# A change to a kernel

A Trainium2 kernel in raw Bass. Each change is traced through the code before it is run; then its result is given, and at the end why.

## The inputs

From the reference program:

~~~python
D_MODEL = 1024
BATCH = 1
SEQ = 256
DEPTH = 1
CHUNK = 64
SG_BLOCK = 128
A_WIDTH = 1024
A_GROUPS = 8
A_GROUP_DIM = A_WIDTH // A_GROUPS
B_WIDTH = 1024
B_GROUPS = 8
CONV_WIDTH = 3
D_FF = 4 * D_MODEL
N_BRANCHES = 2
EPS = 1e-6
IN_COLS = 2 * A_WIDTH + 3 * B_WIDTH + N_BRANCHES * D_MODEL
DEPTH_2 = 2
Q_BLOCK = 128
ROPE_THETA = 500000.0
NORM_EPS = 1e-6
N_MIXERS = 2
DA_HEADS = 8
DA_HEAD_DIM = D_MODEL // (2 * DA_HEADS)
DA_ROT = DA_HEAD_DIM // 4
MLA_HEADS = 16
MLA_Q_RANK = 384
MLA_KV_RANK = 256
MLA_NOPE = 64
MLA_ROPE = 32
MLA_V = 64
FFN_HIDDEN = 2816
N_DA_LAYERS = (DEPTH_2 + N_MIXERS - 1) // N_MIXERS
N_MLA_LAYERS = DEPTH_2 // N_MIXERS
_drawn_inputs = setup_inputs
def setup_inputs(seed=0):
    out = dict(first_inputs(seed))
    for name, value in second_inputs(seed + 1).items():
        if name != "x":
            out[name + "_2"] = value
    return out
def setup_inputs(seed=0):
    import zlib
    import numpy as np
    out = dict(_drawn_inputs(seed))
    spreads = {}
    factors = {'b_gate': 8.0,
     'attn_norm_g_2': 5.714,
     'ffn_norm_g_2': 7.228,
     'da_lam_q1_2': 8.0,
     'da_lam_k1_2': 3.233,
     'da_lam_q2_2': 2.768,
     'da_subln_g_2': 7.923,
     'mla_q_norm_g_2': 25.026,
     'mla_kv_norm_g_2': 30.852,
     'ffn_conv_b_2': 6.789,
     'final_norm_g_2': 32.211}
    for name, (base, spread) in spreads.items():
        noise = np.random.default_rng([zlib.crc32(name.encode()), seed]).standard_normal(out[name].shape)
        drawn = base * np.exp(spread * noise) if base else spread * noise
        out[name] = __import__('jax').numpy.asarray(drawn.astype(out[name].dtype))
    for name, factor in factors.items():
        out[name] = (out[name] * factor).astype(out[name].dtype)
    return out
~~~

## The kernel

This version passes the check below. Parts that the changes do not touch are left out, as marked.

~~~python
from contextlib import ExitStack
import concourse.bass as bass
from concourse import mybir
import numpy as np
ALU = mybir.AluOpType
ACT = mybir.ActivationFunctionType
AX = mybir.AxisListType
F32 = mybir.dt.float32
F32R = mybir.dt.float32r
P = 128
SEQ = 256
TT = SEQ // P
D = 1024
KT = D // P
# ... lines 15 to 18 left out
D_FF = 4 * D
FFN = 2816
FB = FFN // P
DA_HEADS, DA_DIM = 8, 64
DA_ROT = DA_DIM // 4
LAMBDA_INIT = 0.2
MLA_HEADS, NOPE, ROPE, MLA_V = 16, 64, 32, 64
Q_RANK, KV_RANK = 384, 256
HEAD = NOPE + ROPE
THETA = 500000.0
RING = 4
RAW = 2
LEAD = 2
SLOT = 2048
# ... lines 33 to 39 stand in the diff
    COL[_name] = _at
    _at += _rows
VEC0_ROWS = _at
CONV_ROWS = 2 * FB
VEC_TILES = [VEC0_ROWS] + 4 * [2 * CONV_ROWS]
VEC_AT = [sum(VEC_TILES[:k]) for k in range(6)]
# ... lines 46 to 55 left out
N_UQ = N_UKV + 2
N_WO2 = N_UQ + 8
N_FFN1 = N_WO2 + 4
N_END = N_FFN1 + 2 * FB
# ... lines 60 to 64 left out
def uses(n, bank=None):
    bank = bank_of(n) if bank is None else bank
# ... lines 67 to 74 left out
    n0 = gated_stage(n)
# ... lines 76 to 83 left out
    return next((n0 for n0 in (N_FFN0, N_FFN1) if n0 <= n < n0 + 2 * FB), None)
def raw_slot(n):
    n0 = gated_stage(n)
    return n % RAW if n0 is None else n % RAW + RAW * ((n - n0) % 4 // 2)
def loads(n):
    n0 = gated_stage(n)
# ... lines 90 to 96 left out
def constants():
    ident = np.eye(P, dtype=np.float32)
    rots, tables = [], []
    for rot, starts in ((DA_ROT, (0, DA_DIM)), (ROPE, (NOPE,))):
        half = rot // 2
# ... lines 102 to 117 left out
MIX, FF, QKV, FFN0, MLA, FFN1, FINAL = range(7)
SQUARES = [4, 4, 5, 4, 4, 4, 4]
SUMS = [1, 1, 2, 1, 1, 1, 1]
class Steps:
    def __init__(self, eng, sem):
        self.eng, self.sem, self.start, self.base, self.n = eng, sem, 0, 0, 0
    def mark(self, ins):
        ins.then_inc(self.sem, 1)
        self.n += 1
        return self.base + self.n
    def wait(self, value):
        self.eng.wait_ge(self.sem, value)
# ... lines 130 to 137 left out
def build(nc, a, out):
    ctx = ExitStack()
    with ctx:
        def sb(name, shape, dt=F32, scope=ctx):
            return scope.enter_context(nc.sbuf_tensor(name, shape, dt))
        def sem(name):
            return ctx.enter_context(nc.semaphore(name))
        raw = sb("raw", [P, RAW, SLOT])
        whl = sb("whl", [P, RING, 2, SLOT], F32R)
        xT = sb("xT", [P, KT, SEQ])
        hT = sb("hT", [P, KT, 2, SEQ], F32R)
        hf = sb("hf", [P, KT, SEQ])
        lat = sb("lat", [P, 5, 2, SEQ], F32R)
        zT = lat[:, 0:4, :, :].rearrange("p (a b) h s -> p a b h s", a=2)
        const = sb("const", [P, CONST_COLS])
        ident = const[:, 0:P]
        rot_da, rot_mla = const[:, P:2 * P], const[:, 2 * P:3 * P]
        cos_da, sin_da, cos_mla, sin_mla = [const[:, 3 * P + SEQ * k:3 * P + SEQ * (k + 1)] for k in range(4)]
        ones = {w: sb(f"ones_{w}", [P, P]) for w in (D, Q_RANK, KV_RANK)}
        vcol = sb("vcol", [P, VEC_COLS])
        subln = sb("subln", [P, 1])
        ss = sb("ss", [P, 2, SEQ])
        std = sb("std", [P, 2, SEQ])
        rstd = sb("rstd", [P, 2, SEQ])
        t_act = sb("t_act", [P, 2, 2, SEQ])
        t_dve = sb("t_dve", [P, 2, 2, SEQ])
        conv_in = sb("conv_in", [P, 2, 2, SEQ + 2])
# ... lines 165 to 170 stand in the diff
        both_g = sb("both_g", [P, KT])
        scaled = sb("scaled", [P, SEQ])
        r_tok = sb("r_tok", [P, 2 * TT])
        base_m = ExitStack()
        mT = sb("mT", [P, KT, 2, SEQ], F32R, base_m)
        base_m.close()
        base_one = ExitStack()
        mixed = hf
        vtok = sb("vtok", [P, TT, D], F32, base_one)
        wsT = sb("wsT", [P, A_GROUPS, P], F32, base_one)
        bsb = sb("bsb", [P, A_GROUPS, P], F32, base_one)
        aT = sb("aT", [P, KT, 2, SEQ], F32R, base_one)
        cT = sb("cT", [P, KT, 2, SEQ], F32R, base_one)
        base_one.close()
        base_start = ExitStack()
        sb("pad", [P, TT * D + 2 * A_GROUPS * P], F32, base_start)
# ... lines 187 to 189 left out
        x_rows = sb("x_rows", [P, TT, D], F32, base_start)
        base_start.close()
        base_two = ExitStack()
        k_sb = sb("k_sb", [P, MLA_HEADS, SEQ], F32, base_two)
        q_sb = sb("q_sb", [P, MLA_HEADS, SEQ], F32, base_two)
        v_sb = sb("v_sb", [P, TT, D], F32, base_two)
        prob = sb("prob", [P, 2, 2, 3 * P], F32, base_two)
        attn = sb("attn", [P, 2, 3 * P], F32, base_two)
        attnT = sb("attnT", [P, 3 * P], F32, base_two)
        stat = sb("stat", [P, 4, 16], F32, base_two)
        ostat = sb("ostat", [P, 3, 16], F32, base_two)
# ... lines 201 to 209 stand in the diff
        landed = [sem(f"landed{s}") for s in range(2 * RAW)]
        hi_ready = sem("hi_ready")
        lo_ready = sem("lo_ready")
        chunk_used = sem("chunk_used")
        bank_free = [sem(f"bank_free{b}") for b in range(RING)]
        x_landed, ws_landed, vec_landed, const_landed, bsb_landed, lam_landed = [
            sem(s) for s in ("x_landed", "ws_landed", "vec_landed", "const_landed", "bsb_landed", "lam_landed")]
        x_turned, x_read = sem("x_turned"), sem("x_read")
        vec_turned, vec_read = sem("vec_turned"), sem("vec_read")
        ws_turned, ws_read = sem("ws_turned"), sem("ws_read")
        const_set = sem("const_set")
        lam_sum, lam_exp = sem("lam_sum"), sem("lam_exp")
        dve_step, act_step = sem("dve_step"), sem("act_step")
        sq_ready = sem("sq_ready")
        x_ready = sem("x_ready")
        ss_ready, mean_ready, std_ready = sem("ss_ready"), sem("mean_ready"), sem("std_ready")
        hf_ready, h_hi, h_ready = sem("hf_ready"), sem("h_hi"), sem("h_ready")
        final_g_ready = sem("final_g_ready")
        r_ready, r_turned, r_read = sem("r_ready"), sem("r_turned"), sem("r_read")
        v_sq, v_std, v_norm = sem("v_sq"), sem("v_std"), sem("v_norm")
        mix_done, mix_read = sem("mix_done"), sem("mix_read")
        a_f, a_hi, a_ready = sem("a_f"), sem("a_hi"), sem("a_ready")
        c_hi, c_ready = sem("c_hi"), sem("c_ready")
        m_f, m_hi, m_ready = sem("m_f"), sem("m_hi"), sem("m_ready")
        ffs = [{k: sem(f"{k}{l}") for k in ("up_read", "conv_b", "conv_g", "silu", "z_f", "z_hi", "z_ready", "sum_done",
                                     "x_done")}
               for l in range(3)]
        rot_done, rope_done = sem("rot_done"), sem("rope_done")
        score_done, neg_max, prob_ready, attn_ready = [
            sem(s) for s in ("score_done", "neg_max", "prob_ready", "attn_ready")]
        turn_done, turn_read, pv_done, o_ready = [sem(s) for s in ("turn_done", "turn_read", "pv_done", "o_ready")]
        osq_ready, ostd_ready, of_ready, o_turned, o_hi, om_ready = [
            sem(s) for s in ("osq_ready", "ostd_ready", "of_ready", "o_turned", "o_hi", "om_ready")]
        lat_sq, lat_mean, lat_std, lat_hi, lat_ready = [
# ... lines 244 to 250 stand in the diff
        block = ctx.enter_context(nc.Block())
        LATENTS = ((4,), (3, 2), (0, 1))
        K0 = DA_HEADS
        def score_banks(h):
            return bank[0:2] if h == DA_HEADS - 1 else up
        def column(name, k0):
            return lambda kt: vcol[:, COL[name] + k0 + kt:COL[name] + k0 + kt + 1]
        def latent_gain(k):
            return column("mla_q_norm_g_2", 0)(k) if k < 3 else column("mla_kv_norm_g_2", -3)(k)
        def late_z(l, j, units):
            return int(l > 0 and isinstance(j, int) and j >= units - 2)
# ... lines 262 to 265 left out
        def _(sp):
# ... lines 267 to 274 left out
            def load(n, src, i=0):
                _, kts, cols = src.shape
# ... lines 277 to 279 left out
                sp.dma_start(dst, src).then_inc(landed[raw_slot(n)], 16)
            def slot_free(n, i=0):
                if not isinstance(i, int):
                    sp.wait_ge(lo_ready, i * RING + (n - (RAW if gated_stage(n) is None else 2 * RAW) + 1))
                elif raw_before(n) is not None:
                    sp.wait_ge(lo_ready, raw_before(n) + 1)
                if n in (N_FFN0 + RAW, N_FFN1 + RAW):
                    sp.wait_ge(chunk_used, n - RAW - 3)
            sp.dma_start(x_rows[:], a["x"][0].rearrange("(t p) d -> p t d", p=P)).then_inc(x_landed, 16)
            sp.dma_start(const[:], a["constants"]).then_inc(const_landed, 16)
            load(0, w_in[:, :, IN_V:IN_V + PAIR])
            load(1, w_in[:, :, IN_V + PAIR:IN_V + 2 * PAIR])
            for name, rows in VEC_ROWS:
# ... lines 293 to 299 left out
                sp.dma_start(vec_rows[COL[name]:COL[name] + rows, 0, :], src).then_inc(vec_landed, 16)
            for l in range(2):
                taps = a["ffn_conv_w_2"][l].rearrange("k (r c) -> (k r) c", c=P)
                bias = a["ffn_conv_b_2"][l].rearrange("(r c) -> r c", c=P)
                for dst, src in ((vec_rows[0:2 * CONV_ROWS, 1 + 2 * l, :], taps[0:2 * CONV_ROWS, :]),
                                 (vec_rows[0:CONV_ROWS, 2 + 2 * l, :], taps[2 * CONV_ROWS:, :]),
                                 (vec_rows[CONV_ROWS:2 * CONV_ROWS, 2 + 2 * l, :], bias)):
                    sp.dma_start(dst, src).then_inc(vec_landed, 16)
            sp.dma_start(ws_rows[:], a["w_s"][0].rearrange("g i j -> i g j")).then_inc(ws_landed, 16)
            sp.dma_start(bsb[:], a["b_s"].broadcast_to([P, A_GROUPS, P])).then_inc(bsb_landed, 16)
            for j, name in enumerate(("da_lam_q1_2", "da_lam_k1_2", "da_lam_q2_2", "da_lam_k2_2")):
                sp.dma_start(lam_rows[:, j, :], a[name].broadcast_to([P, DA_DIM])).then_inc(lam_landed, 16)
# ... lines 312 to 340 left out
            def load_gated_up(w, n, j, i=0):
                dst = landing(n).rearrange("p (t h c) -> p t h c", h=2, c=P)
                slot_free(n, i)
                for h in range(2):
                    sp.dma_start(dst[:, :, h, :], w[:, :, h, bass.ds(j * P, P)]).then_inc(landed[raw_slot(n)], 16)
# ... lines 346 to 349 left out
            for j in range(4):
                for s in range(3):
                    load(N_DA + 3 * j + s, w_qkv[:, :, s * D + j * PAIR:s * D + (j + 1) * PAIR])
            load_square(N_WO, w_o)
            for l, n0 in ((0, N_FFN0), (1, N_FFN1)):
                if l == 1:
                    load(N_MLA, w_mla[:, :, 2 * PAIR:])
                    load(N_MLA + 1, w_mla[:, :, PAIR:2 * PAIR])
                    load(N_MLA + 2, w_mla[:, :, 0:PAIR])
                    for c in range(2):
                        load(N_UKV + c, w_ukv[:, :, c * D:(c + 1) * D])
# ... lines 361 to 374 stand in the diff
            def weight(n, part, cols, kt, c0, m):
                return whl[:, n % RING, part, kt * cols + c0:kt * cols + c0 + m]
            def hi_lo(act, kt):
                return act[:, kt, 0, :], act[:, kt, 1, :]
            def columns(dst, n, cols, kt, c0, m, act, start, stop):
                hi, lo = act
                mm(dst, weight(n, 0, cols, kt, c0, m), hi, start=start, stop=False, skip_group_check=True)
                mm(dst, weight(n, 0, cols, kt, c0, m), lo, start=False, stop=False, skip_group_check=True)
                return mm(dst, weight(n, 1, cols, kt, c0, m), hi, start=False, stop=stop, skip_group_check=True)
            def tokens(dst, n, w_hi, w_lo, act, t, start, stop):
                hi, lo = act[0][:, t * P:(t + 1) * P], act[1][:, t * P:(t + 1) * P]
                mm(dst, hi, w_hi, start=start, stop=False, skip_group_check=True)
                mm(dst, hi, w_lo, start=False, stop=False, skip_group_check=True)
                return mm(dst, lo, w_hi, start=False, stop=stop, skip_group_check=True)
            def take(n, i=0):
                pe.wait_ge(lo_ready, i * RING + (n + 1))
# ... lines 391 to 393 left out
            def project(n, src, i=0, cols=PAIR, blocks=((0, P), (P, P)), kts=KT, first=None, half=None):
# ... lines 395 to 404 left out
                if half in (None, 1):
                    last.then_inc(chunk_used, 1)
            def project_tokens(n, src, first=None, half=None):
# ... lines 408 to 416 left out
                if half in (None, 1):
                    last.then_inc(chunk_used, 1)
            def h_tile(k):
                return lambda kt: pe.wait_ge(h_ready, KT * k + kt + 1)
            def mean(k, half=0):
                pe.wait_ge(ss_ready, sum(SUMS[:k]) + half + 1)
                if k in (MIX, FINAL):
                    mm(px[:, 0, :], ones[D][:], ss[:, 0, :], start=True, stop=False)
                    mm(px[:, 0, :], ones[D][:], ss[:, 1, :], start=False, stop=False)
                    pe.wait_ge(sq_ready, sum(SQUARES[:k + 1]))
                    mm(px[:, 0, :], ones[D][:], sq[2][:, 0, :], start=False, stop=False)
                    last = mm(px[:, 0, :], ones[D][:], sq[2][:, 1, :], start=False, stop=True)
                else:
                    last = mm(px[:, half, :], ones[D][:], ss[:, half, :], start=True, stop=True)
                last.then_inc(mean_ready, 1)
# ... lines 432 to 466 left out
            def mix_tokens():
                pe.wait_ge(v_norm, TT)
# ... lines 469 to 493 left out
            def ffn(l, n0, units, kts, k):
                f = ffs[l]
                def up_unit(j, m, q, i=0, first=None):
                    n = n0 + m
                    pe.wait_ge(lo_ready, i * RING + (n + 1))
                    if not (isinstance(j, int) and j < 2):
                        pe.wait_ge(f["up_read"], j - 1)
                    order = [(b, kt) for b in range(2) for kt in range(KT)]
                    if first is not None:
                        order.sort(key=lambda at: at[1])
                    for b, kt in order:
                        if first is not None and b == 0:
                            first(kt)
# ... lines 507 to 513 stand in the diff
                    begin = isinstance(j, int) and j == 0
                    end = isinstance(j, int) and j == units - 1
                    for blk in range(KT):
                        for kt in range(kts):
                            z = zT[:, q, kt + late_z(l, j, units), :, :]
                            last = columns(bank[blk // 2][:, blk % 2, :], n, D, kt, blk * P, P,
                                           (z[:, 0, :], z[:, 1, :]),
                                           begin and kt == 0 and blk % 2 == 0, end and kt == kts - 1)
                        if end and blk % 2 == 1 and blk < KT - 1:
                            last.then_inc(f["sum_done"], 1)
                    last.then_inc(chunk_used, 1)
                up_unit(0, 0, 0, first=h_tile(k))
# ... lines 526 to 531 stand in the diff
                up_unit(4, 6, 0)
                with pe.Fori(1, units // 2 - 2) as i:
                    down_unit(i * 2, 3, 0, i)
                    up_unit(i * 2 + 3, 4, 1, i)
                    down_unit(i * 2 + 1, 5, 1, i)
                    up_unit(i * 2 + 4, 6, 0, i)
                if l == 0:
                    down_unit(units - 4, 2 * units - 5, 0)
                    up_unit(units - 1, 2 * units - 4, 1)
                else:
                    up_unit(units - 1, 2 * units - 5, 1)
                    down_unit(units - 4, 2 * units - 4, 0)
                for j in range(units - 3, units):
                    down_unit(j, down_chunk(j, units), j % 2)
# ... lines 546 to 561 left out
            def weigh(h, g, width):
                pe.wait_ge(turn_read, g + 1)
                cols = slice(h * width, (h + 1) * width)
# ... lines 565 to 567 left out
                mm(two, attnT[:, 2 * P:], v_sb[:, 1, cols], start=False, stop=True).then_inc(pv_done, 1)
# ... lines 569 to 666 left out
            pe.wait_ge(bank_free[N_MLA % RING], uses(N_MLA) + 1)
            mm(py[0:HEAD, 0, :], rot_mla[0:HEAD, 0:HEAD], hf[0:HEAD, 5, :], start=True, stop=True).then_inc(kpe_rot, 1)
            pe.wait_ge(lat_ready, 2)
            for c in range(2):
                n = N_UKV + c
                pe.wait_ge(lo_ready, n + 1)
# ... lines 673 to 686 left out
                for t in range(TT):
# ... lines 688 to 691 left out
                    for kt in range(2):
                        w_hi, w_lo = [whl[:, n % RING, part, kt * D:(kt + 1) * D].rearrange(
# ... lines 694 to 697 left out
                    else:
                        last.then_inc(chunk_used, 1)
# ... lines 700 to 726 left out
            for c in range(12):
# ... lines 728 to 743 left out
                    mla_scores(s_one + 1)
                if wt:
                    mla_turn(w_one + 1)
                if ot:
                    mla_outputs(c - 4)
                if wt:
# ... lines 750 to 764 stand in the diff
            fn = nc.scalar.activation
            def split_hi(n, i=0):
                if isinstance(i, int):
                    n, i = n + i * RING, 0
                if n >= N_END:
                    return
                slot, w = n % RING, chunk_words(n)
                act.wait_ge(landed[raw_slot(n)], i * landed_per_pass(n) + landed_count(n))
                if not (isinstance(i, int) and n + i * RING < RING):
                    act.wait_ge(chunk_used, i * RING + (n - RING + 1))
                fn(whl[:, slot, 0, 0:w], landing(n)[:, 0:w], ACT.Copy).then_inc(hi_ready, 1)
            def squares(k, pair_ready):
                fn(eps[:, 1:2], eps[:, 0:1], ACT.Sqrt)
                for c in range(4):
                    pair_ready(c)
                    fn(ss[:] if c == 0 else sq[c - 1], xT[:, 2 * c:2 * c + 2, :],
                       ACT.Square).then_inc(sq_ready, 1)
            def deviation(k, half=0):
                if k not in (MIX, FINAL) and half == 0:
                    fn(eps[:, 1:2], eps[:, 0:1], ACT.Sqrt)
                act.wait_ge(mean_ready, sum(SUMS[:k]) + half + 1)
                both = k == QKV and half == 0
                fn(std[:, half, :], px[:, half, :], ACT.Sqrt,
                   bias=eps[:, 2:3] if both else eps[:, 0:1]).then_inc(std_ready, 1)
            def round_h():
                for kt in range(KT):
                    act.wait_ge(hf_ready, kt + 1)
                    fn(hT[:, kt, 0, :], hf[:, kt, :], ACT.Copy).then_inc(h_hi, 1)
            def round_x(c, gain):
                for kt in (2 * c, 2 * c + 1):
                    fn(hT[:, kt, 0, :], xT[:, kt, :], ACT.Identity, scale=gain(kt)).then_inc(h_hi, 1)
            def square_x(c):
                fn(hf[:, 2 * c:2 * c + 2, :], xT[:, 2 * c:2 * c + 2, :], ACT.Square).then_inc(sq_ready, 1)
# ... lines 798 to 801 left out
            def free_wait(n, i=0):
                act.wait_ge(chunk_used, i * RING + (n + 1))
            act.wait_ge(const_set, 1)
            split_hi(0)
            squares(0, lambda c: act.wait_ge(x_read, c + 1))
# ... lines 807 to 812 left out
            fn(lam[:, 2:4], lam[:, 0:2], ACT.Exp).then_inc(lam_exp, 1)
            for c in range(4):
# ... lines 815 to 817 left out
                fn(vtok[:, :, c * PAIR:(c + 1) * PAIR], bank[c][:], ACT.Gelu).then_inc(bank_free[c], 1)
# ... lines 819 to 821 left out
            for t in range(TT):
                if t > 0:
                    act.wait_ge(v_sq, t)
                fn(t_flat, vtok[:, t, :], ACT.Square, accum_out=vstat[:, 0, t:t + 1]).then_inc(v_sq, 1)
            act.wait_ge(v_sq, TT)
            fn(vstat[:, 1, :], vstat[:, 0, :], ACT.Sqrt, bias=eps[:, 0:1], scale=1.0 / D).then_inc(v_std, 1)
            def mixer(i):
# ... lines 829 to 833 left out
                fn(t_act[:, 1, :, :], bank[0][:], ACT.Copy).then_inc(bank_free[0], 1)
# ... lines 835 to 837 left out
                fn(cT[:, bass.ds(i * 2, 2), 0, :], t_dve[:, 1, :, :], ACT.Copy).then_inc(c_hi, 1)
# ... lines 839 to 842 left out
                fn(t_act[:, 0, :, :], bank[3][:], ACT.Gelu).then_inc(bank_free[3], 1)
                act.wait_ge(a_f, i + 1)
                fn(aT[:, bass.ds(i * 2, 2), 0, :], t_dve[:, 0, :, :], ACT.Copy).then_inc(a_hi, 1)
# ... lines 846 to 848 left out
            with act.Fori(0, 4) as i:
                for s in range(4):
                    n = N_GATE + s
                    split_hi(n + LEAD, i)
                    if s % 2 == 0:
                        free_wait(n, i)
                        for b in range(2):
                            ins = fn(t_act[:, s // 2, b, :], bank[s][:, b, :], ACT.Sigmoid,
                                     bias=vcol[:, bass.ds(i * 2 + (COL["b_gate"] + KT * (s // 2) + b), 1)])
                        ins.then_inc(bank_free[s], 1)
                act.wait_ge(m_f, i + 1)
                fn(mT[:, bass.ds(i * 2, 2), 0, :], t_dve[:, 0, :, :], ACT.Copy).then_inc(m_hi, 1)
            def square_stage(n0, gain):
                for c in range(4):
                    n = n0 + c
                    split_hi(n + LEAD)
                    act.wait_ge(bank_free[n % RING], uses(n) + 1)
                    round_x(c, gain)
                    square_x(c)
            def ffn(l, n0, units, k, gain=None):
                f = ffs[l]
                conv = lambda tap, b, j: vcol[:, bass.ds(j + (conv_col(l - 1, tap) + FB * b), 1)]
                def unit(j, m, i=0, ahead=None):
# ... lines 872 to 880 left out
                    else:
                        last = isinstance(j, int) and j == units - 1
                        act.wait_ge(f["up_read"], j + 1)
                        for b in range(2):
                            ins = fn(conv_out[:, q, b, :], conv_in[:, q, b, 2:], ACT.Identity, bias=conv(3, b, j),
                                     scale=conv(2, b, j))
# ... lines 887 to 890 left out
                        fn(t_act[:, q, 0, :], conv_out[:, q, 0, :], ACT.Silu).then_inc(f["silu"], 1)
                    act.wait_ge(f["z_f"], j + 1)
                    late = late_z(l, j, units)
                    if m > 1 and not late:
                        act.wait_ge(chunk_used, i * RING + (n0 + m + 2))
                    if l == 0:
                        fn(zT[:, q, :, 0, :], t_dve[:, q, :, :], ACT.Copy).then_inc(f["z_hi"], 1)
                    else:
                        fn(zT[:, q, late, 0, :], t_dve[:, q, 0, :], ACT.Copy).then_inc(f["z_hi"], 1)
# ... lines 900 to 910 left out
                passes = units // 2 - 2
# ... lines 912 to 915 left out
                for i in range(whole, passes):
                    unit(i * 2 + 3, 4, i)
                    unit(i * 2 + 4, 6, i)
                if l == 0:
                    unit(units - 1, 2 * units - 4)
                    split_hi(n0 + 2 * units + 1)
# ... lines 922 to 929 stand in the diff
                        round_x(c, gain)
                        if k + 1 != QKV:
                            square_x(c)
            square_stage(N_OUT, column("norm_ff_g", 0))
            ffn(0, N_FF, FF_UNITS, FF, lambda kt: both_g[:, kt:kt + 1])
            square_x_gain()
# ... lines 936 to 938 left out
            def exponentials(h, g, banks):
# ... lines 940 to 945 left out
                for c, b in enumerate(banks):
                    flat = b[:].rearrange("p a b -> p (a b)")
                    for t, cols in enumerate((slice(0, P), slice(P, 3 * P))):
                        k = 2 * c + t
                        ins = fn(prob[:, h % 2, c, cols], flat[:, cols], ACT.Exp, bias=stat[:, h % 4, k:k + 1],
                                 accum_out=stat[:, h % 4, 4 + k:5 + k])
                ins.then_inc(prob_ready, 1)
            def take_reciprocal(which):
                at = TT * which
                act.wait_ge(r_turned, which + 1)
                fn(r_tok[:, at:at + TT], py[:, 1, :].rearrange("p (t q) -> p t q", t=TT)[:, :, 0],
                   ACT.Copy).then_inc(r_read, 1)
                act.wait_ge(r_read, which + 1)
            def take_turned(g):
# ... lines 960 to 962 left out
                fn(attnT[:], pxf[:, 0:3 * P], ACT.Copy).then_inc(turn_read, 1)
            def output_squares(c):
                act.wait_ge(o_ready, c + 1)
                for t in range(TT):
                    for b in range(2):
                        k = 4 * c + 2 * t + b
                        ins = fn(t_act[:, t, b, 0:P], opair[:, t, c, b, :], ACT.Square,
                                 accum_out=ostat[:, 0, k:k + 1])
                ins.then_inc(osq_ready, 1)
            def output_deviation(c):
                act.wait_ge(osq_ready, c + 2)
                fn(ostat[:, 1, 4 * c:4 * c + 8], ostat[:, 0, 4 * c:4 * c + 8], ACT.Sqrt, bias=eps[:, 0:1],
                   scale=1.0 / (2 * DA_DIM)).then_inc(ostd_ready, 1)
            def round_outputs(c):
                act.wait_ge(o_turned, c + 1)
                fn(mT[:, 2 * c:2 * c + 2, 0, :], bank[3 - c % 2][:], ACT.Identity,
                   scale=subln[:, 0:1]).then_inc(o_hi, 1)
# ... lines 980 to 1023 left out
            def latent(s):
                act.wait_ge(bank_free[(N_MLA + s) % RING], uses(N_MLA + s) + 1)
                for k in LATENTS[s]:
                    fn(lat[:, k, 0, :], hf[:, k, :], ACT.Identity, scale=latent_gain(k)).then_inc(lat_hi, 1)
                if s == 0:
                    fn(sq[0][:, 0, :], hf[:, 4, :], ACT.Square).then_inc(lat_sq, 1)
                else:
                    at = min(LATENTS[s])
                    fn(sq[s], hf[:, at:at + 2, :], ACT.Square).then_inc(lat_sq, 1)
            def latent_deviation(half, at):
                act.wait_ge(lat_mean, at + 1)
                fn(std[:, half, :], px[:, half, :], ACT.Sqrt, bias=eps[:, 0:1]).then_inc(lat_std, 1)
# ... lines 1036 to 1044 left out
            for c in range(2):
# ... lines 1046 to 1048 left out
                for t in range(TT):
# ... lines 1050 to 1053 left out
                    fn(v_sb[:, t, c * 512:(c + 1) * 512].rearrange("p (a b) -> p a b", a=2), up[t][:],
                       ACT.Copy, scale=r_tok[:, TT + t:TT + t + 1]).then_inc(v_read, 1)
            for c in range(12):
# ... lines 1057 to 1061 left out
                    if wt:
                        take_turned(DA_HEADS + w_one + b)
                    if sc:
                        exponentials(s_one + b, DA_HEADS + s_one + b, [up[b]])
                if ot:
                    act.wait_ge(o_turned, 4 + c - 4 + 1)
# ... lines 1068 to 1077 stand in the diff
            rows = slice(NOPE, HEAD)
            for h in range(MLA_HEADS):
                ins = nc.gpsimd.tensor_copy(k_sb[rows, h, :], hf[rows, 6, :])
            ins.then_inc(kpe_spread, 1)
        @block.vector
        def _(dve):
            step = Steps(dve, dve_step)
            tt, ts, stt, copy = (nc.vector.tensor_tensor, nc.vector.tensor_scalar, nc.vector.scalar_tensor_tensor,
                                 nc.vector.tensor_copy)
            def split_lo(n, i=0):
                if isinstance(i, int):
                    n, i = n + i * RING, 0
                if n >= N_END:
                    return
                slot, w = n % RING, chunk_words(n)
                dve.wait_ge(hi_ready, i * RING + (n + 1))
                tt(whl[:, slot, 1, 0:w], landing(n)[:, 0:w], whl[:, slot, 0, 0:w].bitcast(F32),
                   ALU.subtract).then_inc(lo_ready, 1)
            def chunk_wait(n, i=0):
                dve.wait_ge(chunk_used, i * RING + (n + 1))
            def add_squares(k, c):
                dve.wait_ge(sq_ready, sum(SQUARES[:k]) + c + 1)
                ins = tt(ss[:], ss[:], sq[c - 1], ALU.add)
                if c == 1:
                    step.wait(step.mark(ins))
                else:
                    ins.then_inc(ss_ready, 1)
# ... lines 1105 to 1107 left out
            def sum_tree(tiles, dst):
                step.wait(step.mark(tt(tiles[:, 0:4, :], tiles[:, 0:4, :], tiles[:, 4:8, :], ALU.add)))
                step.wait(step.mark(tt(tiles[:, 0:2, :], tiles[:, 0:2, :], tiles[:, 2:4, :], ALU.add)))
                return tt(dst, tiles[:, 0, :], tiles[:, 1, :], ALU.add)
            def sum_x(k, half=0):
                dve.wait_ge(sq_ready, sum(SQUARES[:k + 1]))
                sum_tree(hf[:], ss[:, half, :]).then_inc(ss_ready, 1)
            def sum_x_gain():
                for kt in range(KT // 2):
                    last = step.mark(stt(sq_gain[:, kt, :], xT[:, kt, :], final_g[:, kt:kt + 1], xT[:, kt, :],
                                         ALU.mult, ALU.mult))
                step.wait(last)
                dve.wait_ge(sq_ready, sum(SQUARES[:QKV]) + 1)
                sum_tree(sq_gain, ss[:, 0, :]).then_inc(ss_ready, 1)
            def add_pair(k, c):
                dve.wait_ge(sq_ready, sum(SQUARES[:k]) + c + 1)
                a = hf[:, 0:2, :] if c == 1 else ss[:]
                step.wait(step.mark(tt(ss[:], a, hf[:, 2 * c:2 * c + 2, :], ALU.add)))
            def reciprocal_deviation(k, half=0):
                dve.wait_ge(std_ready, sum(SUMS[:k]) + half + 1)
                return nc.vector.reciprocal(rstd[:, half, :], std[:, half, :])
            def over_blocks(row):
                return row.unsqueeze(1).broadcast_to([row.shape[0], 2, SEQ])
            def gain(name, kt):
                c = COL[name] + kt
                return vcol[:, c:c + 1]
            def normalise(name):
                def lo(kt):
                    dve.wait_ge(h_hi, kt + 1)
                    tt(hT[:, kt, 1, :], hf[:, kt, :], hT[:, kt, 0, :].bitcast(F32), ALU.subtract).then_inc(h_ready, 1)
# ... lines 1138 to 1143 left out
            def rest_x(k, c, gain):
                for kt in (2 * c, 2 * c + 1):
                    dve.wait_ge(h_hi, KT * k + kt + 1)
                    stt(hT[:, kt, 1, :], xT[:, kt, :], gain(kt), hT[:, kt, 0, :].bitcast(F32), ALU.mult,
                        ALU.subtract).then_inc(h_ready, 1)
# ... lines 1149 to 1154 left out
            for b in range(KT // 2):
                dve.wait_ge(x_turned, b + 1)
                copy(xT[:, 2 * b:2 * b + 2, :], bank[b][:]).then_inc(x_read, 1)
# ... lines 1158 to 1161 left out
            step.wait(vec)
# ... lines 1163 to 1166 left out
            step.wait(step.mark(tt(final_g[:, 0:KT], vcol[:, of_final], vcol[:, of_final], ALU.mult)))
            ts(final_g[:, 0:KT], final_g[:, 0:KT], EPS, None, ALU.add).then_inc(final_g_ready, 1)
            step.wait(step.mark(reciprocal_deviation(MIX)))
# ... lines 1170 to 1177 left out
            for j in range(2):
                step.wait(step.mark(tt(lam_rows[:, 2 * j, :], lam_rows[:, 2 * j, :], lam_rows[:, 2 * j + 1, :], ALU.mult)))
                ins = nc.vector.tensor_reduce(lam[:, j:j + 1], lam_rows[:, 2 * j, :], AX.X, ALU.add)
                if j == 0:
                    step.wait(step.mark(ins))
# ... lines 1183 to 1186 left out
            step.wait(step.mark(tt(lam[:, 4:5], lam[:, 3:4], lam[:, 2:3], ALU.subtract)))
# ... lines 1188 to 1210 left out
            def mixer(i, spatial=False):
# ... lines 1212 to 1217 left out
                tt(conv_in[:, 0, :, 2:], bank[1][:], t_act[:, 1, :, :], ALU.mult).then_inc(bank_free[1], 1)
                dve.wait_ge(bank_free[1], own)
                for b in range(2):
                    col = lambda tap: vcol[:, bass.ds(i * 2 + (COL["conv_w"] + KT * tap + b), 1)]
                    step.wait(step.mark(convolve(0, b, col)))
                split_lo(n + 2 + LEAD, i)
                chunk_wait(n + 2, i)
                tt(t_dve[:, 1, :, :], conv_out[:, 0, :, :], bank[2][:], ALU.mult).then_inc(bank_free[2], 1)
# ... lines 1226 to 1235 left out
                tt(t_dve[:, 0, :, :], t_act[:, 0, :, :], mixed[:, bass.ds(i * 2, 2), :], ALU.mult).then_inc(a_f, 1)
# ... lines 1237 to 1258 left out
            def square_stage(n0, k, gain):
                for c in range(4):
# ... lines 1261 to 1263 left out
                    tt(xT[:, 2 * c:2 * c + 2, :], xT[:, 2 * c:2 * c + 2, :], bank[n % RING][:],
                       ALU.add).then_inc(bank_free[n % RING], 1)
# ... lines 1266 to 1269 left out
            def ffn(l, n0, units, k, gain=None):
                f = ffs[l]
                def unit(j, m, i=0, ahead=None):
# ... lines 1273 to 1279 left out
                    scale = over_blocks(rstd[:, 0, :])
                    if l == 0:
                        tt(t_act[:, q, :, :], up[q][:], scale, ALU.mult).then_inc(f["up_read"], 1)
# ... lines 1283 to 1288 left out
                    else:
# ... lines 1290 to 1293 left out
                        tt(conv_in[:, q, :, 2:], up[q][:], scale, ALU.mult).then_inc(f["up_read"], 1)
# ... lines 1295 to 1297 left out
                        step.wait(near[0])
                        tap(0, 0).then_inc(f["conv_g"], 1)
                        step.wait(near[1])
                        value = step.mark(tap(0, 1))
                        step.wait(value)
                        dve.wait_ge(f["silu"], j + 1)
                        tt(t_dve[:, q, 0, :], t_act[:, q, 0, :], conv_out[:, q, 1, :], ALU.mult).then_inc(f["z_f"], 1)
# ... lines 1305 to 1307 left out
                    tt(z_lo, z_f, z_hi.bitcast(F32), ALU.subtract).then_inc(f["z_ready"], 1)
                split_lo(n0 + 2)
                step.wait(step.mark(reciprocal_deviation(k)))
# ... lines 1311 to 1313 left out
                passes = units // 2 - 2
# ... lines 1315 to 1321 left out
                    unit(whole * 2 + 3, 4, whole)
                    unit(whole * 2 + 4, 6, whole)
                if l == 0:
                    unit(units - 1, 2 * units - 4)
                    split_lo(n0 + 2 * units + 1)
                else:
# ... lines 1328 to 1352 stand in the diff
                reciprocal_deviation(QKV).then_inc(r_ready, 1)
                dve.wait_ge(r_ready, 1)
                step.wait(step.mark(ts(scaled[:], rstd[:, 0, :], DA_SCALE, None, ALU.mult)))
            def normalise_x():
                step.wait(step.mark(reciprocal_deviation(QKV, 1)))
                for kt in range(KT):
                    stt(xT[:, kt, :], xT[:, kt, :], gain("norm_final_g", kt), rstd[:, 1, :], ALU.mult, ALU.mult)
            def rope_start(r, rows, scale):
                n = rope_chunks[r]
                chunk_wait(n)
                tt(t_dve[0:rows, r % 2, :, :], bank[bank_of(n)][0:rows], over_blocks(scale[0:rows]),
                   ALU.mult).then_inc(bank_free[bank_of(n)], 1)
            def rope_finish(r, rows, cos, sin, dst):
# ... lines 1366 to 1374 left out
                step.wait(two)
                tt(dst, conv_out[0:rows, 0, :, :], conv_out[0:rows, 1, :, :], ALU.add).then_inc(rope_done, 1)
            def row_max(h, g, banks):
# ... lines 1378 to 1380 left out
                step.wait(last)
# ... lines 1382 to 1388 left out
            def weights(h):
                q = h % 4
                dve.wait_ge(prob_ready, h + 1)
                step.wait(step.mark(nc.vector.reciprocal(stat[:, q, 8:12], stat[:, q, 4:8])))
# ... lines 1393 to 1399 left out
                step.wait(first)
# ... lines 1401 to 1404 left out
            def take_outputs(c):
                dve.wait_ge(pv_done, 2 * c + 2)
                copy(opair[:, :, c], py[:].rearrange("p b (t e) -> p t b e", t=TT)).then_inc(o_ready, 1)
            def norm_outputs(c):
# ... lines 1409 to 1411 left out
                step.wait(step.mark(nc.vector.reciprocal(ostat[:, 2, k], ostat[:, 1, k])))
# ... lines 1413 to 1462 left out
            def latent_out(s):
# ... lines 1464 to 1472 left out
                ins.then_inc(bank_free[n % RING], 1)
# ... lines 1474 to 1480 left out
            step.wait(step.mark(reciprocal_deviation(MLA)))
# ... lines 1482 to 1487 left out
            dve.wait_ge(bank_free[N_MLA % RING], uses(N_MLA) + 1)
# ... lines 1489 to 1492 left out
            nc.vector.reciprocal(rstd[:, 1, :], std[:, 1, :]).then_inc(r_ready, 1)
            latent_rest(2)
            dve.wait_ge(kpe_rot, 1)
            step.wait(step.mark(tt(hf[rows, 7, :], py[rows, 0, :], sin_mla[rows], ALU.mult)))
            tt(hf[rows, 6, :], hf[rows, 6, :], hf[rows, 7, :], ALU.add).then_inc(kpe_ready, 1)
            dve.wait_ge(r_ready, 2)
            for c in range(2):
                split_lo(N_UKV + c + LEAD)
                for b in range(RING):
# ... lines 1502 to 1505 left out
                    if c == 1 and b == 0:
                        dve.wait_ge(lat_std, 2)
                        step.wait(step.mark(nc.vector.reciprocal(rstd[:, 0, :], std[:, 0, :])))
                        step.wait(step.mark(ts(scaled[:], rstd[:, 0, :], MLA_SCALE, None, ALU.mult)))
            def mla_head(h):
                q = h % 4
                dve.wait_ge(pv_done, DA_HEADS + h + 1)
                step.wait(step.mark(nc.vector.reciprocal(stat[:, q, 8:10], stat[:, q, 4:6])))
# ... lines 1514 to 1517 left out
            for c in range(12):
# ... lines 1519 to 1530 left out
                if sc:
                    row_max(s_one + 1, DA_HEADS + s_one + 1, [up[1]])
                if wt:
                    mla_head(w_one + 1)
                if ot:
                    dve.wait_ge(o_hi, 4 + c - 4 + 1)
                    tt(mT[:, c - 4, 1, :], bank[3][:, c % 2, :], mT[:, c - 4, 0, :].bitcast(F32),
# ... lines 1538 to 1546 stand in the diff
    nc = bacc.Bacc("TRN2", target_bir_lowering=False, num_devices=1)
    arrays = {name: np.ascontiguousarray(value) for name, value in inputs.items()}
    arrays["constants"] = constants()
    a = {name: nc.dram_tensor(name, v.shape, mybir.dt.from_np(v.dtype), kind="ExternalInput").ap()
         for name, v in arrays.items()}
    out = nc.dram_tensor("out", (1, SEQ, D), F32, kind="ExternalOutput").ap()
    build(nc, a, out)
    r = run_bass_kernel_spmd(nc, [arrays], core_ids=[0])
    return r.results[0]["out"]
~~~

## The check

Each version is built for the chip and then run in the instruction-level simulator with its race detector on. The run must end, and the outputs must be finite and agree with the reference within bounds. A version can fail by a data race, a semaphore race, a deadlock, NaN or inf, wrong values, a read of memory that it has not written, or a refusal by the build. The simulator fills memory that was never written with NaN and refuses most reads of bytes that still belong to an earlier tile. The race detector takes semaphore waits and drains, with what follows from them, as order. Queue order serves between TensorE's matmuls and transposes, except in the row-tile case below; on another engine it does not order a compute instruction's write after an earlier compute instruction's read, whatever the distance. It also counts as data races, when nothing orders them, two engines on one PSUM bank and 32-partition quadrant, reads included; two matmuls from different row tiles of one tiling mode into one bank and quadrant; and two Pool instructions in which different Q7 cores both read or both write the same 16 partitions, the cores being counted from each operand's start partition. A wait on an engine's compute instruction covers its earlier compute instructions. Most reads of SBUF or PSUM bytes last written under another tensor's name are refused, padding included.

## Change 1, to the kernel above

~~~diff
--- before.py
+++ after.py
@@ -33,7 +33,7 @@
 PAIR = 2 * P
 VEC_ROWS = [("norm_mix_g", 8), ("b_gate", 16), ("norm_v_g", 8), ("conv_w", 24), ("norm_ff_g", 8),
             ("norm_final_g", 8), ("attn_norm_g_2", 16), ("ffn_norm_g_2", 16), ("da_subln_g_2", 1),
-            ("mla_q_norm_g_2", 3), ("mla_kv_norm_g_2", 2), ("final_norm_g_2", 8)]
+            ("mla_q_norm_g_2", 3), ("mla_kv_norm_g_2", 2)]
 COL = {}
 _at = 0
 for _name, _rows in VEC_ROWS:
@@ -165,6 +165,7 @@
         conv_out = sb("conv_out", [P, 2, 2, SEQ])
         sq = [conv_out[:, 0], conv_out[:, 1], t_dve[:, 0]]
         vstat = sb("vstat", [P, 3, TT])
+        ystat = sb("ystat", [P, 3, TT])
         lam = sb("lam", [P, 8])
         eps = sb("eps", [P, 4])
         final_g = sb("final_g", [P, 2 * KT])
@@ -201,9 +202,11 @@
         base_two.close()
         raw_more = q_sb[:].rearrange("p (s a) b -> p s (a b)", s=RAW)
         sq_gain = v_sb[:].rearrange("p t (a s) -> p (t a) s", s=SEQ)
+        final_row = k_sb[:].rearrange("p a b -> p (a b)")[:, 0:D]
         otok = hf[:].rearrange("p a b -> p (a b)").rearrange("p (t d) -> p t d", t=TT)
         opair = hf[:].rearrange("p a b -> p (a b)").rearrange("p (t c b e) -> p t c b e", t=TT, c=4, b=2)
-        bank = [ctx.enter_context(nc.psum_tensor(f"bank{i}", [P, 2, SEQ], F32)) for i in range(RING)]
+        banks = ctx.enter_context(nc.psum_tensor("banks", [P, RING, 2, SEQ], F32))
+        bank = [banks[:, i] for i in range(RING)]
         up = [ctx.enter_context(nc.psum_tensor(f"up{i}", [P, 2, SEQ], F32)) for i in range(2)]
         px = ctx.enter_context(nc.psum_tensor("px", [P, 2, SEQ], F32))
         py = ctx.enter_context(nc.psum_tensor("py", [P, 2, SEQ], F32))
@@ -244,7 +247,8 @@
             sem(s) for s in ("lat_sq", "lat_mean", "lat_std", "lat_hi", "lat_ready")]
         kpe_rot, kpe_ready, kpe_spread = sem("kpe_rot"), sem("kpe_ready"), sem("kpe_spread")
         kv_done, k_read, v_read, ov_read = sem("kv_done"), sem("k_read"), sem("v_read"), sem("ov_read")
-        y_ready, y_turned, y_read, y_stored = sem("y_ready"), sem("y_turned"), sem("y_read"), sem("y_stored")
+        final_landed, y_sum, y_sq, y_std = sem("final_landed"), sem("y_sum"), sem("y_sq"), sem("y_std")
+        y_ready, y_stored = sem("y_ready"), sem("y_stored")
         DA_SCALE, MLA_SCALE = DA_DIM ** -0.5, HEAD ** -0.5
         IN_U, IN_V, IN_BG, IN_CG, IN_XS, IN_GA, IN_GB = [D * k for k in range(7)]
         rope_chunks = [N_DA + 3 * (r // 2) + r % 2 for r in range(8)] + [N_UQ + c for c in range(8)]
@@ -361,14 +365,18 @@
                     for c in range(8):
                         load(N_UQ + c, w_uq[:, :, c * 2 * HEAD:(c + 1) * 2 * HEAD])
                     load_square(N_WO2, w_o2)
+                    sp.wait_ge(chunk_used, N_WO2 + 1)
+                    sp.dma_start(final_row, a["final_norm_g_2"].unsqueeze(0).broadcast_to([P, D])).then_inc(final_landed, 16)
                 w_up = a["ffn_w_up_2"][l].rearrange("(t p) (h c) -> p t h c", p=P, h=2)
                 w_down = k_major(a["ffn_w_down_2"][l])
                 load_ffn(n0, FB, lambda n, j, i=0: load_gated_up(w_up, n, j, i),
                          lambda n, j, i=0: load(n, w_down[:, bass.ds(j, 1), :], i))
             for t in range(TT):
-                sp.wait_ge(y_read, 2 * (t + 1))
-                sp.dma_start(out[0, t * P:(t + 1) * P, :], v_sb[:, t, :]).then_inc(y_stored, 16)
-            sp.wait_ge(y_stored, 16 * TT)
+                for half in range(2):
+                    sp.wait_ge(y_ready, 2 * t + half + 1)
+                    cols = slice(half * D // 2, (half + 1) * D // 2)
+                    sp.dma_start(out[0, t * P:(t + 1) * P, cols], v_sb[:, t, cols]).then_inc(y_stored, 16)
+            sp.wait_ge(y_stored, 16 * 2 * TT)
         @block.tensor
         def _(pe):
             mm = nc.tensor.matmul
@@ -507,7 +515,29 @@
                         last = columns(up[q][:, b, :], n, PAIR, kt, b * P, P, hi_lo(hT, kt),
                                        b == 0 and kt == 0, kt == KT - 1)
                     last.then_inc(chunk_used, 1)
+                def inject_x():
+                    for t in range(TT):
+                        for kt in range(KT):
+                            mm(token_sum(t, kt // 4)[:, kt % 4 * P:(kt % 4 + 1) * P], xT[:, kt, t * P:(t + 1) * P], ident,
+                               start=kt % 4 == 0, stop=False, skip_group_check=True)
+                def token_sum(t, half):
+                    return bank[2 * t + half].rearrange("p a b -> p (a b)")
+                def down_tokens(j, m, q, i=0):
+                    n = n0 + m
+                    pe.wait_ge(lo_ready, i * RING + (n + 1))
+                    pe.wait_ge(f["z_ready"], j + 1)
+                    end = isinstance(j, int) and j == units - 1
+                    z = zT[:, q, late_z(l, j, units), :, :]
+                    for t in range(TT):
+                        for half in range(2):
+                            w_hi, w_lo = [weight(n, part, D, 0, half * D // 2, D // 2) for part in range(2)]
+                            last = tokens(token_sum(t, half), n, w_hi, w_lo, (z[:, 0, :], z[:, 1, :]), t, False, end)
+                        if end and t == 0:
+                            last.then_inc(y_sum, 1)
+                    last.then_inc(chunk_used, 1)
                 def down_unit(j, m, q, i=0):
+                    if l == 2:
+                        return down_tokens(j, m, q, i)
                     n = n0 + m
                     pe.wait_ge(lo_ready, i * RING + (n + 1))
                     pe.wait_ge(f["z_ready"], j + 1)
@@ -526,6 +556,8 @@
                 mean(k)
                 up_unit(1, 1, 1)
                 up_unit(2, 2, 0)
+                if l == 2:
+                    inject_x()
                 down_unit(0, 3, 0)
                 up_unit(3, 4, 1)
                 down_unit(1, 5, 1)
@@ -750,15 +782,6 @@
                     mla_weigh(w_one + 1)
             project_square(N_WO2, mT, om_block)
             ffn(2, N_FFN1, FB, 1, FFN1)
-            mean(FINAL)
-            for t in range(TT):
-                for half in range(2):
-                    for k in range(4):
-                        if t == 0:
-                            pe.wait_ge(y_ready, 4 * half + k + 1)
-                        last = nc.tensor.transpose(bank[2 * t + half][:, k // 2, k % 2 * P:(k % 2 + 1) * P],
-                                                   hf[:, 4 * half + k, t * P:(t + 1) * P], ident)
-                    last.then_inc(y_turned, 1)
         @block.scalar
         def _(act):
             step = Steps(act, act_step)
@@ -922,8 +945,7 @@
                 else:
                     unit(units - 1, 2 * units - 5, ahead=(2 * units, 2 * units + 1))
                 if gain is None:
-                    squares(FINAL, lambda c: act.wait_ge(f["x_done"], c + 1))
-                    deviation(FINAL)
+                    fn(eps[:, 1:2], eps[:, 0:1], ACT.Sqrt)
                 else:
                     for c in range(4):
                         act.wait_ge(f["x_done"], c + 1)
@@ -1068,10 +1090,17 @@
                     fn(mT[:, c - 4, 0, :], bank[3][:, c % 2, :], ACT.Copy).then_inc(o_hi, 1)
             square_stage(N_WO2, column("ffn_norm_g_2", KT))
             ffn(2, N_FFN1, FB, FFN1)
-            for g in range(4):
-                t, half = g // 2, g % 2
-                act.wait_ge(y_turned, g + 1)
-                fn(v_sb[:, t, half * 512:(half + 1) * 512], bank[g][:].rearrange("p a b -> p (a b)"), ACT.Copy).then_inc(y_read, 1)
+            y_flat = t_act[:].rearrange("p a b c -> p (a b c)")
+            for t in range(TT):
+                if t == 0:
+                    act.wait_ge(y_sum, 1)
+                else:
+                    act.wait_ge(chunk_used, N_END)
+                    act.wait_ge(y_sq, t)
+                fn(y_flat, banks[:, 2 * t:2 * t + 2].rearrange("p c a b -> p (c a b)"), ACT.Square,
+                   accum_out=ystat[:, 0, t:t + 1]).then_inc(y_sq, 1)
+                act.wait_ge(y_sq, t + 1)
+                fn(ystat[:, 1, t:t + 1], ystat[:, 0, t:t + 1], ACT.Sqrt, bias=eps[:, 0:1], scale=1.0 / D).then_inc(y_std, 1)
         @block.gpsimd
         def _(pool):
             pool.wait_ge(kpe_ready, 1)
@@ -1328,25 +1357,21 @@
                     unit(units - 1, 2 * units - 5, ahead=(2 * units - 1,))
                     split_lo(n0 + 2 * units)
                     split_lo(n0 + 2 * units + 1)
+                if gain is None:
+                    return
                 for c in range(4):
                     if c < 3:
                         dve.wait_ge(f["sum_done"], c + 1)
                     else:
-                        if gain is None:
-                            add_squares(FINAL, 1)
                         chunk_wait(n0 + 2 * units - 1)
                     tt(xT[:, 2 * c:2 * c + 2, :], xT[:, 2 * c:2 * c + 2, :], bank[c][:], ALU.add).then_inc(f["x_done"], 1)
-                    if gain is not None and c > 0:
+                    if c > 0:
                         rest_x(k + 1, c - 1, gain)
-                if gain is None:
-                    add_squares(FINAL, 2)
-                    step.wait(step.mark(reciprocal_deviation(FINAL)))
+                rest_x(k + 1, 3, gain)
+                if k + 1 == QKV:
+                    sum_x_gain()
                 else:
-                    rest_x(k + 1, 3, gain)
-                    if k + 1 == QKV:
-                        sum_x_gain()
-                    else:
-                        sum_x(k + 1)
+                    sum_x(k + 1)
             square_stage(N_OUT, FF, column("norm_ff_g", 0))
             ffn(0, N_FF, FF_UNITS, FF, lambda kt: both_g[:, kt:kt + 1])
             def take_deviation():
@@ -1538,9 +1563,14 @@
                        ALU.subtract).then_inc(om_ready, 1)
             square_stage(N_WO2, FFN1, column("ffn_norm_g_2", KT))
             ffn(2, N_FFN1, FB, FFN1)
-            for kt in range(KT):
-                stt(hf[:, kt, :], xT[:, kt, :], gain("final_norm_g_2", kt), rstd[:, 0, :], ALU.mult,
-                    ALU.mult).then_inc(y_ready, 1)
+            dve.wait_ge(final_landed, 16)
+            for t in range(TT):
+                dve.wait_ge(y_std, t + 1)
+                step.wait(step.mark(nc.vector.reciprocal(ystat[:, 2, t:t + 1], ystat[:, 1, t:t + 1])))
+                for half in range(2):
+                    cols = slice(half * D // 2, (half + 1) * D // 2)
+                    stt(v_sb[:, t, cols], bank[2 * t + half].rearrange("p a b -> p (a b)"), ystat[:, 2, t:t + 1],
+                        final_row[:, cols], ALU.mult, ALU.mult).then_inc(y_ready, 1)
 def kernel(**inputs):
     import concourse.bacc as bacc
     from concourse.bass_utils import run_bass_kernel_spmd
~~~

### Trace

1. The diff, hunk by hunk.
 - `VEC_ROWS` drops the 8 rows of `final_norm_g_2`, the last entry.
 - `ystat` [P,3,2] is added.
 - `final_row` is the first 1024 words of `k_sb`. One PSUM tensor `banks` replaces the four bank tensors.
 - Semaphores: `y_turned`/`y_read` go; `final_landed`, `y_sum`, `y_sq`, `y_std` come.
 - SP: after `load_square(N_WO2, w_o2)`, a wait on `chunk_used` and a DMA into `final_row`. The output leaves in four half-row stores.
 - PE: `inject_x`, `token_sum` and `down_tokens` for l == 2; the final mean and transposes go.
 - ACT: the final squares are replaced by a Sqrt warm-up and, later, a Square over two banks with an accumulator.
 - DVE: the final x update goes; reciprocal and `stt` now run from PSUM into `v_sb`.

2. Rows: the dropped entry was last, so the other `COL` values keep their places. Its printed reader, `gain("final_norm_g_2", kt)`, is removed too. The literal DMA of `vec_rows` follows `VEC_ROWS`. Whether a hidden count of `vec_landed` is a literal lies in left-out lines.

3. PSUM: `banks` is 4×2×256×4 = 8192 bytes per partition, four 2 KiB banks, so `bank[i]` is one bank as before, provided the tensor starts on a bank boundary. With `up`, `px`, `py` the total stays eight. Uses such as `bank[b][:]` still work on a sliced view.

4. `inject_x`: are the banks free, and is xT final? PE reaches it after `mean(k)` for FFN1, which waits on `ss_ready`. That comes from DVE's `square_stage(N_WO2, FFN1, ...)` itself. The stage's adds into xT, which read banks `n % RING`, feed the Square instructions that `add_pair` awaits through `sq_ready`. So both the xT writes and the bank reads are covered.
 For t=0, kt=0..3 go to bank 0 columns 0, 128, 256, 384; only kt=0 has `start`. The first clears the bank's bits and the others overwrite, because the bits are clear there. Then the down matmuls with start False add. The layout is xT[:, kt, tokens].T @ ident = tokens × 128 features, which matches bank 2t+half.

5. `down_tokens`: `weight(n, part, D, 0, half*512, 512)` has 512 columns, one bank. Stationary z is [128, 128 tokens]. j=0 uses chunk 3, q=0; a middle trip uses 3 or 5 plus i*4; the end is j=21, which sets `y_sum` after t=0 and `chunk_used` after t=1. One `chunk_used` per chunk is preserved, so N_END is the final count.

6. ACT tail: t=0 waits `y_sum` 1, reads banks 0–1 while PE writes banks 2–3; no bank is shared. t=1 waits `chunk_used` N_END. The output `y_flat` is [P,1024] over `t_act`; DVE's last read of `t_act` is the z product that sets `z_f`, on which ACT has waited. Reusing `y_flat` at t=1 is covered by `act.wait_ge(y_sq, t)`. A multi-bank read by one instruction is allowed on TRN2, by the Trainium skill's page "Advanced Engine Details and Errata".

7. DVE tail: `y_std` t+1 covers the Square of those banks too. The `stt` has one PSUM tensor, one SBUF tensor and a pointer scalar, all from partition 0. `v_sb` was last read by PE's value products, long before. Stores wait `y_ready` 1..4 and end at 64 = 16·2·2. These counts agree.

8. Who owns the bytes of `final_row` when the DMA lands? `mT = sb("mT", [P, KT, 2, SEQ], F32R, base_m)` is 8·2·256·4 = 16384 bytes, and then `base_m.close()` releases it. `base_one` starts at the same place: `vtok` 8192 + `wsT` 4096 + `bsb` 4096 = 16384. It is closed. `base_start` opens with a `pad` of exactly those 4096 words. `base_two` opens with `k_sb = sb("k_sb", [P, MLA_HEADS, SEQ], F32, base_two)`, 16·256·4 = 16384 bytes. With released space reused from the same point, `k_sb` and `mT` are the same 16 KiB. The MLA loop fits that: mT[:, c-4] covers 512 words, the two heads 2(c-4) and 2(c-4)+1 of `k_sb`, whose scores come earlier.
 So `final_row`, words 0–1023, is mT[:, 0:2, :, :]: contraction tiles 0 and 1, both hi and lo.

9. Is mT dead when the DMA is issued? SP waits `chunk_used, N_WO2 + 1`, which says only that the first of four chunks is finished. `project_square(N_WO2, mT, om_block)` uses mT as the moving operand. `square_stage` adds bank n%RING of chunk c into xT[2c:2c+2], so each chunk is one pair of output blocks over the whole contraction, and each needs tiles 0 and 1.

10. Could the left-out body of `project_square` read tiles 0–1 for all four chunks before chunk N_WO2 completes, by the `half` argument? ACT's `square_stage` does `split_hi(n + LEAD)` and then waits `bank_free[n % RING]`. At c=0 it splits N_WO2+2, then waits for DVE's add of chunk 0; only at c=1 does it split N_WO2+3. DVE takes its bank after that chunk's result. `take` waits `lo_ready` n+1, which follows `hi_ready`. So chunk N_WO2+3 can be multiplied only after chunk N_WO2 is used, whatever the order inside. Its reads of mT[:, 0:2] come after the increment that releases the DMA.

11. Does anything else hold the DMA back? It is issued straight after the wait; SP's earlier waits inside `load_square` concern `lo_ready` of earlier chunks. From `chunk_used` = N_WO2+1, SP writes 4 KiB per partition while PE goes on with chunks +1 to +3, each of 48 matmuls. Nothing orders these. The same address is written under `k_sb` and read under `mT`, so a late read would meet gain values or another tensor's name.

12. Weighing: the rest closes on the printed lines. The DMA into `final_row` against PE's reads of `mT` is unordered on every schedule, since chunk N_WO2+3 must come later. The forecast is a data race, reported when the DMA's write and those reads meet. A refused read of bytes written under another name is the rival symptom of the same fault, and wrong values would follow behind.

Verdict before the run: it fails with a data race (chance of passing: 6 in 100).

### Result

The version failed with a data race.

~~~text
RaceCondition: Single-core race (core 0)
WRITE(k_sb) without proper synchronization with prior op READ(mT) which is PE instruction #6587, but this WRITE is only synchronized with PE instructions through #6584. The current op is SDMA packets on HWDGE queue of SP (qSPDynamicHW) engines 0,1,2,3,4,5,6,7,8,9,10,11,12,13,14,15 (#196 on engine 0).
Prior Instruction I-4871 :  PE Matmult out=[dt.float32@banks_set+1024:[[2048, 128], [1, 256]]] in=[dt.float32r@mT_set:[[4096, 128], [1, 256]], dt.float32r@whl_set+10240:[[16384, 128], [1, 128]]] start_tensor_calc=False stop_tensor_calc=False tile_size=(128, 128) tile_position=(0, 0) 
Current Instruction I-384 :  SP DMACopy wait:S[chunk_used]>=146 out=[dt.float32@k_sb_set:[[4096, 128], [1, 1024]]] in=[dt.float32@final_norm_g_2_set:[[0, 128], [1, 1024]]] queue=qSPDynamicHW mode=Copy oob_is_err=True cce_op=AluOpType.bypass single_packet=False ant_dge_precooked=True  update:S[final_landed]+=16
~~~

## Trying a fix

Steps 8 to 11 found it: `final_row` under `k_sb` covers `mT[:, 0:2]`. SP's `wait:S[chunk_used]>=146` is `N_WO2 + 1`. PE #6587 reads tile 0 of `mT` for chunk 146, past the covered #6584. The repair must wait for all four chunks, count `N_FFN1`; after the weight loads it holds none of them back.

~~~diff
--- before.py
+++ after.py
@@ -366,10 +366,10 @@
                         load(N_UQ + c, w_uq[:, :, c * 2 * HEAD:(c + 1) * 2 * HEAD])
                     load_square(N_WO2, w_o2)
-                    sp.wait_ge(chunk_used, N_WO2 + 1)
-                    sp.dma_start(final_row, a["final_norm_g_2"].unsqueeze(0).broadcast_to([P, D])).then_inc(final_landed, 16)
                 w_up = a["ffn_w_up_2"][l].rearrange("(t p) (h c) -> p t h c", p=P, h=2)
                 w_down = k_major(a["ffn_w_down_2"][l])
                 load_ffn(n0, FB, lambda n, j, i=0: load_gated_up(w_up, n, j, i),
                          lambda n, j, i=0: load(n, w_down[:, bass.ds(j, 1), :], i))
+            sp.wait_ge(chunk_used, N_FFN1)
+            sp.dma_start(final_row, a["final_norm_g_2"].unsqueeze(0).broadcast_to([P, D])).then_inc(final_landed, 16)
             for t in range(TT):
                 for half in range(2):
~~~

`chunk_used` at `N_FFN1`, 149, follows every read of `mT` by `project_square(N_WO2, ...)`, and PE's earlier score reads of `k_sb`. The DMA stands after the last weight load and before the stores, so no load waits for it and DVE's wait for `final_landed` at 16 can still end. No bytes or semaphores are added. The remaining risk is a second fault hidden in the new PSUM tail, whose waits and bank numbers agree on the printed lines. Chance of passing: 86 in 100.

The patched version passed the check.

The run confirms that waiting for `N_FFN1`, with the DMA behind the FFN loads, closes the race and that the new tail passes behind it; the patched version was not run on a chip. The patch cures the fault. It gives up the overlap of the gain load with most of the FFN. No run tested the longer wait or the new place alone, so neither part of the patch is proven necessary by itself.

## Why change 1 failed

The rule that decides the case is the check's rule of ordering: semaphore waits or drains, with what follows from them, must order a DMA's write after an engine's last read of the same bytes. The Trainium skill's DMA page has only the issuing sequencer wait on semaphores, so on a chip the gain can replace operands still to be multiplied and give wrong values; no chip run was made. The passing kernel had no such DMA; it kept the gain in `vcol`.

The trace in hindsight. The forecast was right, by the true cause. Steps 8 and 9 decided it. Recounted: 4096 pad words, 48 matmuls a chunk, eight banks, 64 at the last store wait. One phrase of step 1 is off: the reciprocal runs from `ystat` to `ystat`, and only the `stt` goes from PSUM into `v_sb`.

Step 8 assumed that released space is reused from the same point; the message settles that. Steps 9 to 11 relied on the left-out body of `project_square` being one chunk per output pair; the pair reported fits. Step 2's doubt about a `vec_landed` count is settled in the simulator by the patched version's pass, which keeps the shorter `VEC_ROWS`. No second fault showed.

To carry over. When a DMA is given scratch bytes under a new view, find every tensor that shares those bytes through closed scopes, and check that the waits before the DMA order it after the last reader, here in the fourth chunk and not the first.
